# A change to a kernel

A Trainium2 kernel in raw Bass. Each change is traced through the code before it is run; then its result is given, and at the end why.

## The inputs

From the reference program:

~~~python
D_MODEL = 1024
BATCH = 1
SEQ = 256
DEPTH = 2
D_MIX = D_MODEL
HEAD_DIM = 64
A_HEADS = 6
A_DIM = A_HEADS * HEAD_DIM
IDX_HEADS = 4
IDX_DIM = 64
TOPK_MAX = 256
Q_BLOCK = 128
B_HEADS = 6
B_DK = 64
B_DV = 64
B_DIM = B_HEADS * B_DV
HGRN_CHUNK = 64
C_GROUPS = 4
C_DIM = D_MIX - A_DIM - B_DIM
C_GROUP_DIM = C_DIM // C_GROUPS
C_CHUNK = 128
ROPE_THETA = 10000.0
F_DENSE = 2816
N_EXPERTS = 8
TOP_K = 2
F_EXPERT = 3584
N_DENSE = (DEPTH + 1) // 2
N_MOE = DEPTH // 2
EPS = 1e-6
IN_WIDTHS = (A_DIM, HEAD_DIM, HEAD_DIM, IDX_HEADS * IDX_DIM, IDX_DIM, IDX_HEADS, B_HEADS * B_DK, B_HEADS * B_DK, B_HEADS * B_DV, B_HEADS * B_DV, 2 * C_DIM)
IN_DIM = sum(IN_WIDTHS)
N_MEM = 256
SC_WIDTH = D_MODEL // 2
SC_GROUPS = 8
CONV_K = 3
POOL_WIDTH = D_MODEL // 2
POOL_WINDOWS = (2, 4, 8, 16)
POOL_GROUP = POOL_WIDTH // len(POOL_WINDOWS)
EVEN_IN = 3 * SC_WIDTH + POOL_WIDTH
EVEN_MIX = SC_WIDTH + POOL_WIDTH
ML_HEADS = 4
ML_HEAD_DIM = 128
ML_WIDTH = ML_HEADS * ML_HEAD_DIM
def setup_inputs(seed=0):
    out = dict(first_inputs(seed))
    for name, value in second_inputs(seed + 1).items():
        if name != "x":
            out[name + "_2"] = value
    return out
def setup_inputs(seed=0):
    import zlib
    import numpy as np
    out = dict(_drawn_inputs(seed))
    spreads = {}
    factors = {'hgrn_out_norm': 4.284,
     'gmlp_vnorm_g': 5.027,
     'gmlp_vnorm_b': 3.792,
     'gmlp_b_s': 6.053,
     'norm_xattn_g_2': 8.0,
     'mem_norm_g_2': 5.849,
     'od_q_norm_g_2': 8.0,
     'od_kv_norm_g_2': 8.0,
     'od_ml_norm_g_2': 3.313}
    for name, (base, spread) in spreads.items():
        noise = np.random.default_rng([zlib.crc32(name.encode()), seed]).standard_normal(out[name].shape)
        drawn = base * np.exp(spread * noise) if base else spread * noise
        out[name] = __import__('jax').numpy.asarray(drawn.astype(out[name].dtype))
    for name, factor in factors.items():
        out[name] = (out[name] * factor).astype(out[name].dtype)
    return out
~~~

## The kernel

This version passes the check below. Parts that the changes do not touch are left out, as marked.

~~~python
from contextlib import ExitStack
import numpy as np
import concourse.bass as bass
from concourse import mybir
F32 = mybir.dt.float32
R32 = mybir.dt.float32r
I32 = mybir.dt.int32
U8 = mybir.dt.uint8
ALU = mybir.AluOpType
ACT = mybir.ActivationFunctionType
AX = mybir.AxisListType.X
P = 128
S = 256
# ... lines 14 to 26 left out
QKW = NOPE + ROPE_W
# ... lines 28 to 32 left out
RING = 6
# ... lines 34 to 61 left out
def chain(eng, sem):
    done = [0]
    def step(ins):
        done[0] += 1
        ins.then_inc(sem, 1)
        eng.wait_ge(sem, done[0])
    return step
def signal(eng, ins, sem, value):
    ins.then_inc(sem, 1)
    eng.wait_ge(sem, value)
# ... lines 72 to 74 left out
    at, before = 0, {}
    for name, times in events.items():
        before[name] = at
# ... lines 78 to 96 left out
def gemm_jobs(core, view, col, w, k, release, early=None):
# ... lines 98 to 112 left out
def start_job(core, sp, j):
    loads, _ = core.jobs[j]
    for off, k, w, src in loads:
        dst = core.ring[:, j % RING, off:off + k * (w[0] if isinstance(w, tuple) else w)]
        sp.dma_start(dst.rearrange('p (k w) -> p k w', k=k), src).then_inc(core.landed[j % RING], 16)
def wait_job(core, pe, j):
    pe.wait_ge(core.landed[j % RING], LOAD * (j // RING + 1))
def proj(core, name, src, waits, tiles, hi, ready=None, beside=None):
    st = dict(kind='proj', name=name, src=src, waits=waits, ready=ready, tiles=[], hi=hi, s0=core.n_split,
# ... lines 122 to 125 left out
    for view, col, w, k, ksrc, layout, evac, dst in tiles:
# ... lines 127 to 129 left out
        jobs = [(j, k0, kk, core.n_split + i) for i, (j, k0, kk) in enumerate(jobs)]
        core.n_split += len(jobs)
        st['tiles'].append(dict(t=t, jobs=jobs, w=w, k=k, ksrc=ksrc, layout=layout, evac=evac, dst=dst))
# ... lines 133 to 136 left out
def proj_pe(c, pe, st):
# ... lines 138 to 141 left out
    for tl in st['tiles']:
# ... lines 143 to 146 left out
        for j, k0, kk, s in tl['jobs']:
            pe.wait_ge(c.s['proj_lo'], s + 1)
            wh, wl = (chunks(x, kk, w) for x in (st['hi'][(s - st['s0']) % len(st['hi'])], c.ring[:, j % RING, :]))
# ... lines 150 to 172 left out
def proj_out(c, tl, half):
    w = tl['w']
    bank = c.pb[4 + 2 * (tl['t'] % 2) + half]
    if tl['layout'] == 'tok':
        return bank[:, 0:w], tl['dst'](half)
    n = w // (2 * P)
    return bank[:, 0:n * S].rearrange('p (u t) -> p u t', u=n), tl['dst'](half * n, n)
def proj_split_act(c, act, st, j, kk, w, s):
    wait_job(c, act, j)
    H = len(st['hi'])
    if s - H >= st['s0']:
# ... lines 184 to 186 left out
    act.activation(r32(st['hi'][(s - st['s0']) % H][:, 0:n]), c.ring[:, j % RING, 0:n], ACT.Copy)\
       .then_inc(c.s['proj_hi'], 1)
def proj_split_dve(c, dve, st, j, kk, w, s):
# ... lines 190 to 192 left out
    dve.tensor_tensor(r32(words), words, high(st['hi'][(s - st['s0']) % len(st['hi'])][:, 0:n]), ALU.subtract)\
       .then_inc(c.s['proj_lo'], 1)
def first_split(c, eng, st, i):
    if st is None:
        return
    if st['kind'] == 'ffn':
        (ffn_hi if eng is c.act else ffn_lo)(c, eng, st, i, 0, 0)
    else:
        j, k0, kk, s = [x for tl in st['tiles'] for x in tl['jobs']][i]
        w = st['tiles'][0]['w']
        (proj_split_act if eng is c.act else proj_split_dve)(c, eng, st, j, kk, w, s)
def proj_act(c, act, st):
    for sem, v in st['waits']:
        act.wait_ge(c.s[sem], v)
    def evacuate(tl):
        if tl['evac'] == 'copy':
            act.wait_ge(c.s['proj_done'], 2 * tl['t'] + 1)
            src, dst = proj_out(c, tl, 0)
            act.activation(dst, src, ACT.Copy).then_inc(c.s['proj_evac_a'], 1)
    before = None
    for tl in st['tiles']:
        for j, k0, kk, s in tl['jobs']:
            if s >= st['s0'] + st['presplit']:
# ... lines 216 to 220 left out
        before = tl
    evacuate(before)
def proj_dve(c, dve, st):
    def evacuate(tl):
        t, w = tl['t'], tl['w']
        if tl['evac'] == 'copy':
            dve.wait_ge(c.s['proj_done'], 2 * t + 2)
            src, dst = proj_out(c, tl, 1)
            dve.tensor_copy(dst, src).then_inc(c.s['proj_evac_b'], 1)
            return
        for half in range(2):
            dve.wait_ge(c.s['proj_done'], 2 * t + 1 + half)
            src, dst = proj_out(c, tl, half)
            if tl['evac'] == 'add':
                signal(dve, dve.tensor_tensor(dst, src, dst, ALU.add), c.s['proj_evac_' + 'ab'[half]], t + 1)
            else:
                tmp = c.tmp[:, 0:w]
                gate = c.grow[:, 0, tl['evac']:tl['evac'] + w]
                signal(dve, dve.tensor_tensor(tmp, src, gate, ALU.mult), c.s['proj_evac_' + 'ab'[half]], t + 1)
                c.vstep(dve.tensor_tensor(dst, dst, tmp, ALU.add))
    before = None
    for tl in st['tiles']:
        for j, k0, kk, s in tl['jobs']:
            if s >= st['s0'] + st['presplit']:
# ... lines 245 to 251 left out
        before = tl
# ... lines 253 to 259 left out
def norm_act(c, act, st):
# ... lines 261 to 275 left out
    for j in range(4):
        act.wait_ge(c.s['norm_turned'], 4 * k + j + 1)
        for i in range(2):
            kc = 2 * j + i
            scale, shift = st['scale'](kc), st['shift'](kc) if st['shift'] else 0.0
            o = act.activation(r32(c.hT[:, kc, :]), c.pb[j][:, i * S:i * S + S],
                               ACT.Identity if st['shift'] else ACT.Copy, bias=shift, scale=scale)
# ... lines 283 to 294 left out
        dve.tensor_scalar(c.xn[:, n, :], st['src'][:, n, :], c.rstd[:, n:n + 1], None, ALU.mult)\
# ... lines 296 to 382 left out
def ffn_sp(c, sp, st):
# ... lines 384 to 408 left out
    with sp.Fori(1, (steps - 1) // 2) as it:
        for r in (1, 0):
            i = it * 2 + (2 - r)
            for q, back in ((0, 0), (1, 0), (2, 1)):
                sp.wait_ge(c.s['ffn_gu' if q < 2 else 'ffn_down'], i * 2 + (base - 2 - 2 * back))
                par = (r + back) % 2
                ffn_load(c, sp, st, q, i - back, (j0 + 3 * par + q) % RING)
# ... lines 416 to 420 left out
def ffn_ada_sp(c, sp, st, i):
    for a, part, k in ffn_ada_parts(i):
# ... lines 423 to 426 left out
        for h, src in enumerate(ada_source(c, st['ada'], part, k)):
# ... lines 428 to 435 left out
def ffn_loop(eng, st, body):
# ... lines 437 to 443 left out
    with eng.Fori(1, steps // 2) as it:
# ... lines 445 to 449 left out
def split_hi(c, act, st, q, r, m, hi, landed, sem):
    slot = ffn_slot(st, q, r)
    landed(q, r, m)
    act.activation(r32(hi[slot]), c.ring[:, slot, :], ACT.Copy).then_inc(sem, 1)
# ... lines 454 to 523 left out
def ffn_act(c, act, st):
# ... lines 525 to 531 left out
    def copyT(n, m):
        act.wait_ge(c.s[f'ffn_turned{n}'], m + (steps * k + 1))
        act.activation(r32(c.faT[:, n, :, :]), c.pb[6 + n][:, 0:2 * P].rearrange('p (a t) -> p a t', a=2),
                       ACT.Copy).then_inc(c.s[f'ffn_T_hi{n}'], 1)
# ... lines 536 to 599 left out
def ada_job(core, layer, part, k):
    loads = [(i * D, 1, D, a.unsqueeze(1)) for i, a in enumerate(ada_source(core, layer, part, k))]
# ... lines 602 to 604 left out
def ada_add(c, dve, layer, part, k, w):
    n = ada_number(layer, part, k)
    if k == 0:
        if n:
            dve.wait_ge(c.s['ada_folded'], n // KD)
        ins = dve.tensor_scalar(c.ada[:, :], w, c.condT[:, k:k + 1], None, ALU.mult)
    else:
        dve.wait_ge(c.s['ada_sum'], n)
        ins = dve.scalar_tensor_tensor(c.ada[:, :], w, c.condT[:, k:k + 1], c.ada[:, :], ALU.mult, ALU.add)
    ins.then_inc(c.s['ada_sum'], 1)
# ... lines 615 to 622 left out
def ada_fold_rows_pe(c, pe, layer, banks):
    pe.wait_ge(c.s['ada_sum'], ada_number(layer, 2, KD))
    for i, bank in enumerate(banks):
        mm = pe.matmul(bank, c.ones[:, 0:P], c.ada[:, i * 512:i * 512 + 512], start=True, stop=True)
    mm.then_inc(c.s['ada_folded'], 1)
def ada_cols_dve(c, dve, layer, part, src):
# ... lines 629 to 631 left out
    signal(dve, dve.tensor_tensor(c.modC[:, lo:lo + 16], src, c.col2[:, bias:bias + 16], ALU.add),
# ... lines 633 to 636 left out
def ada_rows_dve(c, dve, layer, banks):
    dve.wait_ge(c.s['gate_bias'], 32 * (layer + 1))
    dve.wait_ge(c.s['ada_folded'], 3 * layer + 3)
    for i, bank in enumerate(banks):
        row = c.grow[:, i // 2, (i % 2) * 512:(i % 2) * 512 + 512]
        dve.tensor_tensor(row, row, bank, ALU.add).then_inc(c.s['ada_rows'], 1)
def gate_rows(c, act, layer):
    for g, vec in enumerate(ADA_PARTS[2]):
        act.dma_start(c.grow[:, g, :], c.t['b_ada'][layer:layer + 1, vec * D:vec * D + D]
                      .partition_broadcast(P)).then_inc(c.s['gate_bias'], 16)
def ada_dve(c, dve, st):
    dve.wait_ge(c.s['cond_ready'], 1)
    for i, j in enumerate(st['own']):
# ... lines 650 to 656 left out
def setup_act(c, act):
# ... lines 658 to 661 left out
    for i, name in enumerate(('positions', 'positions_2')):
# ... lines 663 to 670 left out
    def load(dst, src):
        act.dma_start(dst, src).then_inc(c.s['early_loaded'], 16)
# ... lines 673 to 677 left out
def setup_late_act(c, act):
    t = c.t
    def load(dst, src):
        act.dma_start(dst, src).then_inc(c.s['late_loaded'], 16)
# ... lines 682 to 690 left out
def setup_pool(c, pool):
# ... lines 692 to 716 left out
    step(pool.memset(c.AT[:, :, :, :], 0.0))
    pool.memset(c.sink[:, :], 0.0).then_inc(c.s['consts_ready'], 1)
LEVELS = (64, 32, 16, 8, 4, 2, 1)
def setup_angles(c, dve):
# ... lines 721 to 737 left out
    signal(dve, dve.tensor_scalar(c.ang[:, :], c.ang[:, :], 3.1415925, -3.1415925, ALU.min, ALU.max),
           c.s['angles_ready'], 1)
    step(dve.scalar_tensor_tensor(c.angc[:, :], c.ang[:, :], -1.0, c.ang[:, :], ALU.mult, ALU.min))
    signal(dve, dve.tensor_scalar(c.angc[:, :], c.angc[:, :], float(np.pi / 2), None, ALU.add),
           c.s['angles_ready'], 2)
def setup_columns(c, dve):
    for i, (buf, n) in enumerate(((c.col1, NCOL1), (c.col2, NCOL2))):
        dve.wait_ge(c.s['setup_turned'], i + 2)
        c.vstep(dve.tensor_copy(buf[:, 0:n], c.pb[i][:, 0:n]))
def setup_spatial(c, dve):
    for i in range(2):
        dve.wait_ge(c.s['setup_turned'], i + 4)
        c.vstep(dve.tensor_tensor(c.wsT[:, 4 * i:4 * i + 4, :], c.pb[6 + i][:, :].rearrange('p (g t) -> p g t', g=4),
                                  c.triT[:, :].unsqueeze(1).broadcast_to([P, 4, P]), ALU.mult))
def setup_masks(c, dve):
# ... lines 753 to 755 left out
    for i, b in enumerate(LEVELS):
        step(dve.tensor_scalar(c.bits[:, :], c.xor[:, :], int(np.log2(b)), None, ALU.logical_shift_right))
        step(dve.scalar_tensor_tensor(c.lmask[:, i, :], c.bits[:, :], 1.0, c.less[:, :], ALU.is_equal, ALU.mult))
    step(dve.tensor_tensor(c.lmask[:, len(LEVELS), :], c.iotaS[:, :], c.iotaT[:, :], ALU.is_equal))
# ... lines 760 to 764 left out
def setup_pe(c, pe):
# ... lines 766 to 769 left out
    for i, (buf, n) in enumerate(((c.prow1, NCOL1), (c.prow2, NCOL2))):
# ... lines 771 to 790 left out
def attend_pe(c, pe, a):
# ... lines 792 to 794 left out
    for n in range(NT):
        call, s = a['calls'][n], a['keys'](n)
        for bank, rows in enumerate(a['banks']):
            for u, i in enumerate(rows):
# ... lines 799 to 816 left out
        for out, terms in a['pv'](n):
            for x, (v, blk, m) in enumerate(terms):
                mm = pe.matmul(out, v, c.PT[:, blk * P:(blk + m) * P], start=x == 0, stop=x == len(terms) - 1)
        mm.then_inc(c.s['att_out'], 1)
def attend_dve(c, dve, a):
    H = a['heads']
    L = c.L[:, :].rearrange('p (h s) -> p h s', s=S)
    for n in range(NT):
        call, s = a['calls'][n], a['keys'](n)
        if a['mask'] is not None:
# ... lines 827 to 829 left out
        for bank, rows in enumerate(a['banks']):
            m, i = len(rows), rows[0]
            src = c.pb[bank][:, 0:m * S].rearrange('p (h s) -> p h s', s=S)[:, :, 0:s]
            if a['mask'] is None:
                c.vstep(dve.tensor_copy(L[:, i:i + m, 0:s], src))
            else:
                mask = a['mask'](n).unsqueeze(1).broadcast_to([P, m, s])
                c.vstep(dve.tensor_tensor(L[:, i:i + m, 0:s], src, mask, ALU.add))
# ... lines 838 to 844 left out
        dve.tensor_tensor(L[:, 0:H, 0:s], L[:, 0:H, 0:s], c.rsum[:, 0:H].unsqueeze(2).broadcast_to([P, H, s]),
# ... lines 846 to 858 left out
def attend_act(c, act, a):
    H = a['heads']
    for n in range(NT):
# ... lines 862 to 868 left out
        for b in range(0, call['nb'], 2):
            act.wait_ge(c.s['att_turned'], call['t0'] + b + 1)
            w = min(4, nblk - 4 * b) * P
            act.activation(c.PT[:, 4 * b * P:4 * b * P + w], c.pb[4 + b % 3][:, 0:w], ACT.Copy)\
# ... lines 873 to 875 left out
        act.activation(r32(c.hT[:, lo:hi, n * P:n * P + P]), c.pb[7][:, 0:(hi - lo) * P]
                       .rearrange('p (m t) -> p m t', t=P), ACT.Copy).then_inc(c.s['att_mix_hi'], 1)
def rotate(c, dve, x, out, heads, half, cos, sin, s1, s2):
# ... lines 879 to 883 left out
    c.vstep(dve.tensor_tensor(v1, x4, cos.unsqueeze(1).unsqueeze(1).broadcast_to(full), ALU.mult))
    c.vstep(dve.tensor_tensor(v2, x4, sin.unsqueeze(1).unsqueeze(1).broadcast_to(full), ALU.mult))
    c.vstep(dve.tensor_tensor(o4[:, :, 0, :], v1[:, :, 0, :], v2[:, :, 1, :], ALU.subtract))
    c.vstep(dve.tensor_tensor(o4[:, :, 1, :], v1[:, :, 1, :], v2[:, :, 0, :], ALU.add))
def dsa_stage(core, k, evacuated):
    c = core
    order = [0, 2, 4, 1, 3, 5]
    a = dict(heads=A_HEADS, scale=HD ** -0.5, banks=[[0, 1], [2], [3, 4], [5]],
# ... lines 892 to 894 left out
             mask=lambda n: c.sel[:, n, 0:P * (n + 1)],
# ... lines 896 to 910 left out
def dsa_dve(c, dve, st):
# ... lines 912 to 935 left out
    for n in range(NT):
# ... lines 937 to 940 left out
        for h in range(IDX_HEADS):
# ... lines 942 to 944 left out
            else:
                ins = dve.scalar_tensor_tensor(score, r, c.iw[:, n, h:h + 1], score, ALU.mult, ALU.add)
                if h < IDX_HEADS - 1:
                    c.vstep(ins)
        ins.then_inc(c.s['dsa_score'], 1)
# ... lines 950 to 953 left out
        src = score
        for r in range(TOPK // 8):
            c.vstep(dve.max(top, src))
            if r < TOPK // 8 - 1:
                c.vstep(dve.match_replace(work, top, src, TAKEN))
                src = work
        thr = c.top8[:, 7:8]
        sel, eq, pre = c.sel[:, n, 0:s], c.eq[:, 0:s], c.work[:, 0:s]
        c.vstep(dve.tensor_scalar(sel, score, thr, None, ALU.is_gt, ALU.add, accum_out=c.cnt[:, 0:1]))
        c.vstep(dve.tensor_scalar(c.cnt[:, 1:2], c.cnt[:, 0:1], -1.0, float(TOPK), ALU.mult, ALU.add))
        c.vstep(dve.tensor_scalar(eq, score, thr, None, ALU.is_equal))
        c.vstep(dve.tensor_tensor_scan(pre, c.ones[:, 0:s], eq, 0.0, ALU.mult, ALU.add))
        c.vstep(dve.scalar_tensor_tensor(eq, pre, c.cnt[:, 1:2], eq, ALU.is_le, ALU.mult))
        c.vstep(dve.tensor_tensor(sel, sel, eq, ALU.add))
        dve.tensor_scalar(sel, sel, 1.0, -NEG, ALU.subtract, ALU.mult).then_inc(c.s['dsa_sel'], 1)
    attend_dve(c, dve, st['att'])
def dsa_pool(c, pool, st):
    k = st['k']
    for buf, sem_in, sem_out, fill in ((c.score, 'dsa_score', 'dsa_causal', LOWEST), (c.sel, 'dsa_sel', 'dsa_bias', NEG)):
        for n in range(NT):
            pool.wait_ge(c.s[sem_in], 2 * k + n + 1)
            v = buf[:, n, 0:P * (n + 1)]
            pool.affine_select(out=v, in_=v, compare_op=ALU.is_ge, fill=fill, base=n * P,
                               pattern=[[-1, P * (n + 1)]], channel_multiplier=1).then_inc(c.s[sem_out], 1)
def dsa_pe(c, pe, st):
    k = st['k']
    rot = c.xn[:, :, :].rearrange('p n d -> p (n d)')
    for sem, v in st['evacuated']:
        pe.wait_ge(c.s[sem], v)
    if k == 0:
        ada_fold_cols_pe(c, pe, 0, 1, c.pb[4][:, 0:16])
    for n in range(NT):
        pe.wait_ge(c.s['dsa_rot'], 2 * k + n + 1)
        for m in range(7):
            mm = pe.transpose(c.pb[2 * n + m // 4][:, (m % 4) * P:(m % 4) * P + P],
                              rot[:, (n * 7 + m) * P:(n * 7 + m) * P + P], c.ident[:, :])
            if m in (3, 6):
                mm.then_inc(c.s['dsa_turned'], 1)
    pe.wait_ge(c.s['dsa_rT_a'], 2 * k + 2)
    pe.wait_ge(c.s['dsa_rT_b'], 2 * k + 2)
    for n in range(NT):
        s = P * (n + 1)
        for g in range(2):
            for u in range(2):
                mm = pe.matmul(c.pb[2 * n + g][:, u * S:u * S + s], c.rT[HD * g:HD * g + HD, 4 + u, n * P:n * P + P],
                               c.rT[HD * g:HD * g + HD, 6, 0:s], start=True, stop=True)
        mm.then_inc(c.s['dsa_index'], 1)
    pe.wait_ge(c.s['ada_cols'], 2 * k + 2)
    attend_pe(c, pe, st['att'])
def dsa_act(c, act, st):
    k = st['k']
    if k:
        gate_rows(c, act, k)
    for n in range(NT):
        act.wait_ge(c.s['dsa_turned'], 4 * k + 2 * n + 1)
        act.activation(c.rT[:, 0:4, n * P:n * P + P], c.pb[2 * n][:, :].rearrange('p (m t) -> p m t', t=P),
                       ACT.Copy).then_inc(c.s['dsa_rT_a'], 1)
    for n in range(NT):
        s = P * (n + 1)
        act.wait_ge(c.s['dsa_index'], 2 * k + n + 1)
        rel = c.L[:, n * 1024:n * 1024 + 1024].rearrange('p (h s) -> p h s', s=S)
        for g in range(2):
            ins = act.activation(rel[:, 2 * g:2 * g + 2, 0:s],
                                 c.pb[2 * n + g][:, :].rearrange('p (u s) -> p u s', s=S)[:, :, 0:s],
                                 ACT.Relu, scale=HD ** -0.5)
        ins.then_inc(c.s['dsa_rel'], 1)
    attend_act(c, act, st['att'])
HG_LEVELS = ['cross'] + list(LEVELS) + ['diag']
HG_GROUPS = 1 + 2 * (len(LEVELS) + 1)
HG_EXPS = len(LEVELS) + 1
def hg_groups():
    return [(lv, n) for lv in range(len(HG_LEVELS)) for n in ((1,) if lv == 0 else (0, 1))]
def hg_buffers(c):
    w = PAIRS * S
    zT = c.zT[:, :, :].rearrange('p m t -> p (m t)')
    PT = c.PT[:, :]
    b = Core()
    b.q, b.f = zT[:, 0:w], zT[:, w:2 * w]
    b.D = [zT[:, 2 * w:3 * w], zT[:, 3 * w:4 * w]]
    b.k, b.b = zT[:, 4 * w:5 * w], PT[:, 0:w]
    b.QK = [PT[:, w:2 * w], c.L[:, 1024:1024 + w]]
    b.cross = c.L[:, 0:w]
# ... lines 1036 to 1041 stand in the diff
    k = st['k']
    h = hg_buffers(c)
    for sem, v in st['evacuated']:
        dve.wait_ge(c.s[sem], v)
    def to_act(ins, sem='hg_gate'):
        ins.then_inc(c.s[sem], 1)
    to_act(magnitude(dve, h.D[0], h.f))
    if k:
        lb = COL2['hgrn_lb_logits']
        c.vstep(dve.tensor_tensor(c.lbd[:, 0:3], c.col2[:, lb:lb + 3], c.col2[:, lb + 3:lb + 6], ALU.subtract))
        c.vstep(dve.tensor_scalar(c.lbd[:, 3:6], c.lbd[:, 0:3], -1.0, None, ALU.mult))
        to_act(magnitude(dve, c.lbe[:, :], c.lbd[:, :]))
    dve.wait_ge(c.s['hg_log'], 1 if k == 0 else 4)
    c.vstep(dve.scalar_tensor_tensor(h.b, h.f, 0.0, h.D[0], ALU.min, ALU.subtract))
    if k:
        c.vstep(dve.scalar_tensor_tensor(c.lbl[:, :], c.lbd[:, :], 0.0, c.lbe[:, :], ALU.min, ALU.subtract))
    to_act(dve.tensor_tensor(h.k, h.b, h.f, ALU.subtract))
    lf = h.b
    if k:
        for p in range(PAIRS):
            v = slice(p * S, p * S + S)
            c.vstep(dve.tensor_scalar(h.D[1][:, v], h.b[:, v], c.lbd[:, p:p + 1], None, ALU.add))
        to_act(magnitude(dve, h.D[1], h.D[1]))
        for p in range(PAIRS):
            v = slice(p * S, p * S + S)
            c.vstep(dve.tensor_scalar(h.b[:, v], h.b[:, v], c.lbl[:, p:p + 1], c.lbl[:, 3 + p:4 + p], ALU.add, ALU.max))
        dve.wait_ge(c.s['hg_log'], 6)
        c.vstep(dve.tensor_tensor(h.b, h.b, h.D[1], ALU.add))
    c.vstep(dve.tensor_copy(h.D[0], lf))
    for p in range(PAIRS):
        v = slice(p * S, p * S + S)
        c.vstep(dve.tensor_tensor_scan(h.b[:, v], c.resume[:, :], h.D[0][:, v], 0.0, ALU.mult, ALU.add))
    dve.wait_ge(c.s['hg_log'], 2 if k == 0 else 5)
    b4 = h.b.rearrange('p (a c t) -> p a c t', a=PAIRS, c=4)
    n_exp = HG_EXPS * k
    def diff(lv):
        Dn = h.D[lv % 2]
        B = HG_LEVELS[lv]
        if B == 'cross':
            d4 = Dn.rearrange('p (a c t) -> p a c t', a=PAIRS, c=4)
            half = [P, PAIRS, 2, CHUNK]
            last = b4[:, :, :, CHUNK - 1:CHUNK]
            c.vstep(dve.tensor_tensor(d4[:, :, 0:2, :], b4[:, :, 0:2, :], last[:, :, 0:2, :].broadcast_to(half), ALU.subtract))
            one = [P, PAIRS, CHUNK]
            c.vstep(dve.tensor_tensor(d4[:, :, 0, :], d4[:, :, 0, :], last[:, :, 1, :].broadcast_to(one), ALU.subtract))
            c.vstep(dve.tensor_copy(d4[:, :, 2, :], b4[:, :, 2, :]))
            ins = dve.tensor_tensor(d4[:, :, 3, :], b4[:, :, 3, :], last[:, :, 2, :].broadcast_to(one), ALU.add)
        elif B == CHUNK:
            dv, bv = by_block(Dn, B), by_block(h.b, B)
            nb = S * PAIRS // (2 * B)
            c.vstep(dve.tensor_tensor(dv[:, :, 0:B], bv[:, :, 0:B], bv[:, :, B - 1:B].broadcast_to([P, nb, B]), ALU.subtract))
            ins = dve.tensor_copy(dv[:, :, B:2 * B], bv[:, :, B:2 * B])
        else:
            dv, bv = by_block(Dn, B), by_block(h.b, B)
            nb = S * PAIRS // (2 * B)
            ins = dve.tensor_tensor(dv, bv, bv[:, :, B - 1:B].broadcast_to([P, nb, 2 * B]), ALU.subtract)
        ins.then_inc(c.s['hg_diff'], 1)
    def queries_keys(lv):
        B = P if HG_LEVELS[lv] == 'cross' else HG_LEVELS[lv]
        dve.wait_ge(c.s['hg_exp'], n_exp + lv + 1)
        if lv >= 2:
            dve.wait_ge(c.s['hg_pairs'], HG_GROUPS * k + (1 + 2 * (lv - 2)))
        o, e = by_block(h.QK[lv % 2], B), by_block(h.D[lv % 2], B)
        c.vstep(dve.tensor_tensor(o[:, :, 0:B], e[:, :, 0:B], by_block(h.k, B)[:, :, 0:B], ALU.mult))
        dve.tensor_tensor(o[:, :, B:2 * B], e[:, :, B:2 * B], by_block(h.q, B)[:, :, B:2 * B], ALU.mult)\
           .then_inc(c.s['hg_QK'], 1)
    groups = hg_groups()
    def take(lv):
        for g, (glv, n) in enumerate(groups):
            if glv != lv:
                continue
# ... lines 1113 to 1125 stand in the diff
        if lv == 0:
# ... lines 1127 to 1133 stand in the diff
    dve.wait_ge(c.s['hg_square'], 2 * (k + 1))
    dve.tensor_reduce(c.hss[:, :], h.sq.rearrange('p (m v) -> p m v', v=HD), AX, ALU.add).then_inc(c.s['hg_ss'], 1)
    for n in range(NT):
        dve.wait_ge(c.s['hg_silu'], 2 * k + n + 1)
        g = c.z[:, n, Z_BG:Z_BG + 384].rearrange('p (m v) -> p m v', v=HD)
        c.vstep(dve.tensor_tensor(g, g, c.onorm[:, k, :].unsqueeze(1).broadcast_to([P, B_HEADS, HD]), ALU.mult))
    dve.wait_ge(c.s['rstd_ready'], st['rstd'])
    o3 = h.o.rearrange('p (m v) -> p m v', v=HD)
    c.vstep(dve.tensor_tensor(o3, o3, c.hrstd[:, :].unsqueeze(2).broadcast_to([P, NT * B_HEADS, HD]), ALU.mult))
    for n in range(NT):
        dve.tensor_tensor(c.mix[:, n, 384:768], h.o[:, n * 384:n * 384 + 384], c.z[:, n, Z_BG:Z_BG + 384], ALU.mult)\
           .then_inc(c.s['mix_ready'], 1)
def hgrn_act(c, act, st):
    k = st['k']
    h = hg_buffers(c)
    def log_one_plus(buf, n_in, n_out):
        act.wait_ge(c.s['hg_gate'], n_in)
        signal(act, act.activation(buf, buf, ACT.Exp, scale=-1.0), c.s['hg_log_e'], c.n_log_e + 1)
        c.n_log_e += 1
        act.activation(buf, buf, ACT.Ln, bias=1.0).then_inc(c.s['hg_log'], 1)
    g0, l0 = (0, 0) if k == 0 else (2, 2)
    log_one_plus(h.D[0], g0 + 1, l0 + 1)
    if k:
        log_one_plus(c.lbe[:, :], g0 + 2, l0 + 2)
        act.wait_ge(c.s['hg_gate'], g0 + 3)
        for p in range(PAIRS):
            v = slice(p * S, p * S + S)
            ins = act.activation(h.k[:, v], h.k[:, v], ACT.Exp, bias=c.lbl[:, p:p + 1])
        ins.then_inc(c.s['hg_log'], 1)
        log_one_plus(h.D[1], g0 + 4, l0 + 4)
    else:
        act.wait_ge(c.s['hg_gate'], 2)
        act.activation(h.k, h.k, ACT.Exp).then_inc(c.s['hg_log'], 1)
    for lv in range(HG_EXPS):
        B = P if HG_LEVELS[lv] == 'cross' else HG_LEVELS[lv]
        act.wait_ge(c.s['hg_diff'], HG_EXPS * k + lv + 1)
# ... lines 1170 to 1175 stand in the diff
        signal(act, act.activation(o, c.pb[n][:, 0:384], ACT.Copy), c.s['hg_o'], 2 * k + n + 1)
        act.activation(h.sq[:, n * 384:n * 384 + 384], o, ACT.Square).then_inc(c.s['hg_square'], 1)
def hgrn_pool(c, pool, st):
    pool.wait_ge(c.s['hg_ss'], st['k'] + 1)
    c.pstep(pool.tensor_scalar(c.hms[:, :], c.hss[:, :], 1.0 / HD, EPS, ALU.mult, ALU.add))
    pool.tensor_tensor(c.hrstd[:, :], c.hms[:, :], c.neghalf[:, 0:NT * B_HEADS], ALU.pow).then_inc(c.s['rstd_ready'], 1)
def hgrn_pe(c, pe, st):
    k = st['k']
    h = hg_buffers(c)
    for g, (lv, n) in enumerate(hg_groups()):
        if lv < HG_EXPS:
            pe.wait_ge(c.s['hg_QK'], HG_EXPS * k + lv + 1)
            keys = queries = h.QK[lv % 2]
# ... lines 1189 to 1195 stand in the diff
        for par in range(2):
            half = slice(HD * par, HD * par + HD)
            for p in range(PAIRS):
                mm = pe.matmul(c.pb[2 * (g % 4) + par][:, p * P:p * P + P],
# ... lines 1200 to 1206 stand in the diff
            out = c.pb[n][:, hd * HD:hd * HD + HD]
            v = slice(Z_BI + hd * HD, Z_BI + hd * HD + HD)
            mm = pe.matmul(out, c.AT[:, n, i, :], c.z[:, n, v], start=True, stop=n == 0)
            if n:
                mm = pe.matmul(out, h.cross[:, i * P:i * P + P], c.z[:, 0, v], start=False, stop=True)
        mm.then_inc(c.s['hg_out'], 1)
def gmlp_act(c, act, st):
    k = st['k']
    for n in range(NT):
        uv = c.z[:, n, Z_UV:Z_UV + 512]
        act.activation(uv, uv, ACT.Gelu).then_inc(c.s['gm_gelu'], 1)
    for n in range(NT):
        act.wait_ge(c.s['gm_centred'], 2 * k + n + 1)
        act.activation(c.L[:, 0:256], c.z[:, n, Z_UV + 256:Z_UV + 512], ACT.Square,
                       accum_out=c.gss[:, n:n + 1]).then_inc(c.s['gm_ss'], 1)
        act.wait_ge(c.s['gm_ss'], 2 * k + n + 1)
    for n in range(NT):
        g = c.z[:, n, Z_BG:Z_BG + 384]
        act.activation(g, g, ACT.Silu).then_inc(c.s['hg_silu'], 1)
def gmlp_pool(c, pool, st):
    k = st['k']
    pool.wait_ge(c.s['gm_ss'], 2 * (k + 1))
    c.pstep(pool.tensor_scalar(c.gms[:, :], c.gss[:, :], 1.0 / 256, EPS, ALU.mult, ALU.add))
    pool.tensor_tensor(c.grstd[:, :], c.gms[:, :], c.neghalf[:, 0:NT], ALU.pow).then_inc(c.s['rstd_ready'], 1)
def gmlp_dve(c, dve, st):
    k = st['k']
    for sem, v in st['evacuated']:
        dve.wait_ge(c.s[sem], v)
    for n in range(NT):
        v = c.z[:, n, Z_UV + 256:Z_UV + 512]
        dve.wait_ge(c.s['gm_gelu'], 2 * k + n + 1)
        c.vstep(dve.tensor_reduce(c.gsum[:, n:n + 1], v, AX, ALU.add))
        c.vstep(dve.tensor_scalar(c.gsum[:, n:n + 1], c.gsum[:, n:n + 1], 1.0 / 256, None, ALU.mult))
        signal(dve, dve.tensor_scalar(v, v, c.gsum[:, n:n + 1], None, ALU.subtract), c.s['gm_centred'], 2 * k + n + 1)
    dve.wait_ge(c.s['rstd_ready'], st['rstd'])
    for n in range(NT):
        v = c.z[:, n, Z_UV + 256:Z_UV + 512]
        c.vstep(dve.scalar_tensor_tensor(v, v, c.grstd[:, n:n + 1], c.vng[:, k, :], ALU.mult, ALU.mult))
        dve.tensor_tensor(v, v, c.vnb[:, k, :], ALU.add).then_inc(c.s['gm_v'], 1)
    for n in range(NT):
        dve.wait_ge(c.s['gm_mixed'], 2 * k + n + 1)
        for g in range(4):
            bs = COL2['gmlp_b_s'] + 4 * k + g
            u = c.z[:, n, Z_UV + 64 * g:Z_UV + 64 * g + 64]
            ins = dve.scalar_tensor_tensor(c.mix[:, n, 768 + 64 * g:832 + 64 * g], c.pb[2 + n][:, 64 * g:64 * g + 64],
                                           c.col2[:, bs:bs + 1], u, ALU.add, ALU.mult)
        ins.then_inc(c.s['mix_ready'], 1)
def gmlp_pe(c, pe, st):
    k = st['k']
    pe.wait_ge(c.s['att_mixT'], 2 * (k + 1))
    for n in range(NT):
        pe.wait_ge(c.s['gm_v'], 2 * k + n + 1)
        for g in range(4):
            at = Z_UV + 256 + 64 * g
            mm = pe.matmul(c.pb[2 + n][:, 64 * g:64 * g + 64], c.wsT[:, 4 * k + g, :], c.z[:, n, at:at + 64],
                           start=True, stop=True)
        mm.then_inc(c.s['gm_mixed'], 1)
    ada_fold_rows_pe(c, pe, k, [bank[:, :] for bank in c.pb[4:8]])
def turn_stage(core, k, chunks, ready):
    st = dict(kind='turn', k=k, ready=ready, banks=[chunks[i:i + 2] for i in range(0, len(chunks), 2)],
              b0=core.turn['b'])
    core.turn['b'] += len(st['banks'])
    return st
def turn_pe(c, pe, st):
    for sem, v in st['ready']:
        pe.wait_ge(c.s[sem], v)
    for b, chunks in enumerate(st['banks']):
        for i, ch in enumerate(chunks):
            for n in range(NT):
                mm = pe.transpose(c.pb[b][:, i * S + n * P:i * S + n * P + P], c.mix[:, n, ch * P:ch * P + P], c.ident[:, :])
        mm.then_inc(c.s['turned'], 1)
def turn_act(c, act, st):
    for b, chunks in enumerate(st['banks']):
        m = len(chunks)
        act.wait_ge(c.s['turned'], st['b0'] + b + 1)
        act.activation(r32(c.hT[:, chunks[0]:chunks[0] + m, :]), c.pb[b][:, 0:m * S].rearrange('p (m t) -> p m t', t=S),
                       ACT.Copy).then_inc(c.s['turn_hi'], 1)
def turn_dve(c, dve, st):
    for b, chunks in enumerate(st['banks']):
        m = len(chunks)
# ... lines 1287 to 1293 left out
def even_dve(c, dve, st):
# ... lines 1295 to 1309 left out
    for g, w in enumerate(POOL_WINDOWS):
# ... lines 1311 to 1333 left out
def xa_stage(core, ready):
    c = core
    a = dict(heads=XA_HEADS, scale=XA_D ** -0.5, banks=[[0, 1], [2, 3]], keys=lambda n: S,
             q=lambda i, n: c.zT[:, i, n * P:n * P + P], k=lambda i, n: c.zT[:, 8 + i, :], mask=None,
# ... lines 1338 to 1353 left out
def mlstm_dve(c, dve, st):
# ... lines 1355 to 1373 left out
    signal(dve, dve.tensor_copy(c.gcols[:, :], c.pb[1][:, 0:4 * H]), c.s['ml_vector'], ML_VECTOR['cols'] + 1)
    w = c.PT[:, 0:3 * H * P].rearrange('p (x h t) -> p x h t', x=3, h=H)
    for x, (m, n) in enumerate(ML_TILES):
        for h in range(H):
            row = c.pb[2 + h // 2][:, (h % 2) * S + n * P:(h % 2) * S + n * P + P]
            a = c.gcols[:, m * H + h:m * H + h + 1]
            if m == n:
                ins = dve.scalar_tensor_tensor(w[:, x, h, :], row, a, c.maskK[:, :], ALU.add, ALU.min)
            else:
                ins = dve.tensor_scalar(w[:, x, h, :], row, a, 0.0, ALU.add, ALU.min)
        ins.then_inc(c.s['ml_vector'], 1)
# ... lines 1385 to 1395 left out
    for n in range(NT):
        bank = c.pb[0 if n == 0 else 7]
        out = c.mix[:, n, 0:512].rearrange('p (h v) -> p h v', h=H)
        c.vstep(dve.tensor_tensor(out, bank[:, :].rearrange('p (h v) -> p h v', h=H),
                                  c.mden[:, n * H:n * H + H].unsqueeze(2).broadcast_to([P, H, P]), ALU.mult))
# ... lines 1401 to 1409 left out
    for n in range(NT):
        out = c.mix[:, n, 0:512].rearrange('p (h v) -> p h v', h=H)
        c.vstep(dve.tensor_tensor(out, out, c.mrstd[:, n * H:n * H + H].unsqueeze(2).broadcast_to([P, H, P]), ALU.mult))
# ... lines 1413 to 1416 left out
def mlstm_act(c, act, st):
    r = c.grows
    act.wait_ge(c.s['ml_vector'], ML_VECTOR['abs'] + 1)
    signal(act, act.activation(r[:, 2, :], r[:, 2, :], ACT.Exp, scale=-1.0), c.s['ml_scalar'], ML_SCALAR['log'] + 1)
# ... lines 1421 to 1434 left out
def mlstm_pe(c, pe, st):
# ... lines 1436 to 1442 left out
    for x, (m, n) in enumerate(ML_TILES):
# ... lines 1444 to 1448 left out
    for i, row in enumerate((4, 6)):
# ... lines 1450 to 1457 left out
    for n in range(NT):
        pe.wait_ge(c.s['ml_vector'], ML_VECTOR['sw'] + (1 if n == 0 else 3))
        bank = c.pb[0 if n == 0 else 7]
        for h in range(H):
            xs = [x for x, (_, nn) in enumerate(ML_TILES) if nn == n]
            for i, x in enumerate(xs):
# ... lines 1464 to 1467 left out
            for i, x in enumerate(xs):
# ... lines 1469 to 1473 left out
def mla_in_act(c, act, st):
    for i, (at, m) in enumerate(LATENTS):
# ... lines 1476 to 1479 left out
def mla_in_pool(c, pool, st):
    pool.wait_ge(c.s['la_ss'], 4)
    for i, (_, m) in enumerate(LATENTS):
# ... lines 1483 to 1485 left out
def mla_in_dve(c, dve, st):
    dve.wait_ge(c.s['rstd_ready'], st['rstd'])
    for i, (at, m) in enumerate(LATENTS):
# ... lines 1489 to 1508 left out
def mla_stage(core, ready):
    c = core
    a = dict(heads=MLA_HEADS, scale=QKW ** -0.5, banks=[[0, 1], [2, 3], [4, 5], [6, 7]],
             keys=lambda n: P * (n + 1),
             q=lambda i, n: c.zT[0:QKW, i, n * P:n * P + P], k=lambda i, n: c.zT[0:QKW, 8 + i, 0:P * (n + 1)],
             mask=lambda n: c.maskQ2[:, P - n * P:2 * P], mask_ready=lambda n: [],
# ... lines 1515 to 1519 left out
def mla_dve(c, dve, st):
# ... lines 1521 to 1523 left out
    for n in range(NT):
# ... lines 1525 to 1527 left out
        kr = c.z[:, n, OD_KR:OD_KR + ROPE_W].unsqueeze(1)
        rotate(c, dve, kr, kr, 1, ROPE_W // 2, cos, sin, c.PT[:, 0:32], c.PT[:, 256:288])
        c.vstep(dve.tensor_copy(kcat[:, n, :, NOPE:QKW], kr.broadcast_to([P, MLA_HEADS, ROPE_W])))
# ... lines 1531 to 1534 left out
def mla_evacuate(c, eng, par):
    for b in range(par, 8, 2):
        n, what, h0 = b // 4, (b // 2) % 2, 4 * (b % 2)
        eng.wait_ge(c.s['la_T'], b + 1)
        src = c.pb[b][0:QKW, :].rearrange('p (h t) -> p h t', h=4)
        dst = c.zT[0:QKW, 8 * what + h0:8 * what + h0 + 4, n * P:n * P + P]
        ins = eng.tensor_copy(dst, src) if par else eng.activation(dst, src, ACT.Copy)
        ins.then_inc(c.s['la_T_' + 'ab'[par]], 1)
# ... lines 1543 to 1578 left out
def moe_load(c, sp, q, e, i, m, slot, sem):
    w = c.ring[:, slot, :]
    if q < 2:
        w = w.rearrange('p (k s n) -> p k s n', k=4, s=2)
        for s, view in enumerate((c.moe_gate, c.moe_up)):
# ... lines 1584 to 1619 left out
def overflow(c, eng, run):
    eng.wait_ge(c.s['me_count'], 1)
    most = eng.value_load(c.count[0:1, 0:1], min_val=0, max_val=S)
    with eng.If(most > P):
# ... lines 1624 to 1636 left out
def moe_experts(eng, expert):
    with eng.Fori(0, (N_EXP - 2) // 2) as pair:
# ... lines 1639 to 1642 left out
def moe_body_loop(eng, body, extra, next_extra, end):
    def expert(e, m0, half, known):
        last = known == N_EXP - 1
        with eng.Fori(1, GATHER_STEP // 2) as it:
# ... lines 1647 to 1658 left out
    moe_experts(eng, expert)
# ... lines 1660 to 1749 left out
def moe_pe(c, pe, st):
# ... lines 1751 to 1753 left out
    for n in range(NT):
        for i, h in enumerate((c.hL, c.hT)):
# ... lines 1756 to 1769 left out
    for i, buf in enumerate((c.slots, c.gates)):
# ... lines 1771 to 1792 left out
def moe_pass_act(c, act, st, p):
    E = moe_sems(c, p)
    def take_gather(e, half, g, src):
        act.wait_ge(E['gathered'], e * 4 + (g + 1 + moe_before(p, 'gathered')))
        for i in range(2):
            kc = 2 * g + i
            ins = act.activation(r32(c.hTe[half][:, kc, :]), src[:, i * P:i * P + P], ACT.Identity,
                                 bias=c.modC[:, 16 + kc:17 + kc], scale=c.modA[:, 8 + kc:9 + kc])
        ins.then_inc(E['hTa'], 1)
# ... lines 1802 to 1809 left out
    def body(r, m, ahead, extra):
# ... lines 1811 to 1817 left out
        act.activation(r32(c.faT[:, 0, :, :]), c.pb[7][:, 0:2 * P].rearrange('p (a t) -> p a t', a=2), ACT.Copy)\
# ... lines 1819 to 1822 left out
    def take_sum(e, known=None):
        act.wait_ge(E['down'], (e + 1) * MOE_STEPS + moe_before(p, 'down'))
        for h in range(2):
            ins = act.activation(c.ye[:, h * 512:h * 512 + 512], c.pb[4 + h][:, :], ACT.Copy)
        ins.then_inc(E['ye'], 1)
# ... lines 1828 to 1838 left out
def moe_pass_dve(c, dve, st, p):
    E = moe_sems(c, p)
    def one_hot(e1):
        for n in range(NT):
            ins = dve.tensor_tensor(c.onehot[:, n, :], c.slotF2[:, p * P:p * P + P],
                                    c.slots[:, n, bass.ds(e1 - 1, 1)].broadcast_to([P, P]), ALU.is_equal)
        ins.then_inc(E['onehot'], 1)
    def take_gather(e, half, g, src):
        dve.wait_ge(E['hTa'], e * 4 + (g + 1 + moe_before(p, 'hTa')))
        hTe, hLe = c.hTe[half], c.hLe[half]
        for i in range(2):
            kc = 2 * g + i
            ins = dve.tensor_scalar(hLe[:, kc, :], src[:, i * P:i * P + P], c.modA[:, 8 + kc:9 + kc],
                                    c.modC[:, 16 + kc:17 + kc], ALU.mult, ALU.add)
        signal(dve, ins, E['hLe_sum'], e * 4 + (g + 1 + moe_before(p, 'hLe_sum')))
# ... lines 1854 to 1887 left out
def moe_dve(c, dve, st):
# ... lines 1889 to 1902 left out
    signal(dve, dve.tensor_scalar(c.mexp[:, :], c.mexp[:, :], 0.0, None, ALU.min), c.s['mo_vector'], MO_VECTOR['logit_less'] + 1)
# ... lines 1904 to 1916 left out
    signal(dve, dve.tensor_scalar(c.slots[:, :, :], c.slots[:, :, :], 1.0, None, ALU.subtract), c.s['mo_vector'], MO_VECTOR['slots'] + 1)
    dve.wait_ge(c.s['mo_tensor'], MO_TENSOR['rows'] + 1)
    dve.tensor_copy(c.mrows[:, :, :], c.pb[2][0:N_EXP, :].rearrange('p (a t) -> p a t', a=2)).then_inc(c.s['mo_vector'], 1)
    for b in range(8):
        dve.wait_ge(c.s['mo_tensor'], MO_TENSOR['spread'] + b + 1)
        dst = (c.slotsB, c.gatesB)[b // 4][:, 2 * (b % 4):2 * (b % 4) + 2, :]
        signal(dve, dve.tensor_copy(dst, c.pb[4 + b % 4][:, :].rearrange('p (e t) -> p e t', e=2)),
# ... lines 1924 to 1937 left out
def make_plan(c):
# ... lines 1939 to 1951 left out
    def norm(src, scale, shift=None, waits=None, mod=0):
# ... lines 1953 to 1958 left out
    def tok(view, lo, hi, dst, k=KD, ksrc=0, evac='copy'):
        return [(view, a, min(512, hi - a), k, ksrc, 'tok', evac,
                 (lambda n, a=a: dst(n, a - lo, min(512, hi - a)))) for a in range(lo, hi, 512)]
# ... lines 1962 to 2002 left out
    for l in range(2):
# ... lines 2004 to 2008 left out
        else:
            v = rows_view(t['od_w_in_2'][0])
            dst = lambda n, off, w: c.z[:, n, off:off + w]
            p = add(proj(c, 'od_in', c.hsplit, [], feat(v, 0, 1024, 0) + tok(v, 1024, 2728, dst), c.hi_in, h))
# ... lines 2013 to 2024 left out
        dst = lambda n, off, w: c.z[:, n, off:off + w]
        add(proj(c, 'xa_kv', c.hsplit, [], feat(v, 0, 512, 8) + tok(v, 512, 1024, dst), c.hi_in, h))
# ... lines 2027 to 2036 left out
    for i, st in enumerate(st for st in stages if st['kind'] in POOL and st['kind'] != 'dsa'):
        st['rstd'] = i + 1
    last_tile = None
    for st, after in zip(stages, stages[1:]):
# ... lines 2041 to 2047 left out
def build(nc, tensors, out, stop=None):
    c = Core()
    c.t = tensors
    with ExitStack() as ctx:
# ... lines 2052 to 2062 left out
        c.pb = [ctx.enter_context(nc.psum_tensor(f'bank{i}', [P, 512], F32)) for i in range(8)]
# ... lines 2064 to 2077 left out
        c.AT = shared('AT', [P, NT, B_HEADS, P])
# ... lines 2079 to 2093 left out
        c.lmask = sb('lmask', [P, len(LEVELS) + 1, P], U8)
# ... lines 2095 to 2129 left out
        c.hLe = [a[:, 0:KD * P].rearrange('p (k t) -> p k t', k=KD)
                 for a in (c.AT[:, :, :, :].rearrange('p n h t -> p (n h t)'), c.ada)]
# ... lines 2132 to 2220 left out
DVE = dict(ada=ada_dve, norm=norm_dve, proj=proj_dve, dsa=dsa_dve, gmlp=gmlp_dve, hgrn=hgrn_dve, turn=turn_dve,
           ffn=ffn_dve, moe=moe_dve, even=even_dve, xa=xa_dve, mlstm=mlstm_dve, mla_in=mla_in_dve, mla=mla_dve,
           final=final_dve)
# ... lines 2224 to 2238 left out
~~~

## The check

Each version is built for the chip and then run in the instruction-level simulator with its race detector on. The run must end, and the outputs must be finite and agree with the reference within bounds. A version can fail by a data race, a semaphore race, a deadlock, NaN or inf, wrong values, a read of memory that it has not written, or a refusal by the build. The simulator fills memory that was never written with NaN and refuses most reads of bytes that still belong to an earlier tile. The race detector takes semaphore waits and drains, with what follows from them, as order. Queue order serves between TensorE's matmuls and transposes, except in the row-tile case below; on another engine it does not order a compute instruction's write after an earlier compute instruction's read, whatever the distance. It also counts as data races, when nothing orders them, two engines on one PSUM bank and 32-partition quadrant, reads included; two matmuls from different row tiles of one tiling mode into one bank and quadrant; and two Pool instructions in which different Q7 cores both read or both write the same 16 partitions, the cores being counted from each operand's start partition. A wait on an engine's compute instruction covers its earlier compute instructions. Most reads of SBUF or PSUM bytes last written under another tensor's name are refused, padding included.

## Change 1, to the kernel above

~~~diff
--- before.py
+++ after.py
@@ -1036,6 +1036,29 @@
     b.o = c.xn[:, 0, 0:w]
     b.sq = c.xn[:, 1, 0:w]
     return b
+HG_PLAIN = 5
+def hgrn_taken(c, eng, k, g):
+    if g < HG_PLAIN:
+        eng.wait_ge(c.s['hg_copied'], HG_PLAIN * k + g + 1)
+    else:
+        eng.wait_ge(c.s['hg_taken'], (HG_GROUPS - HG_PLAIN) * k + (g - HG_PLAIN) + 1)
+def hgrn_copy_act(c, act, k, lv):
+    h = hg_buffers(c)
+    for g, (glv, n) in enumerate(hg_groups()):
+        if glv != lv:
+            continue
+        act.wait_ge(c.s['hg_pairs'], HG_GROUPS * k + g + 1)
+        for par in range(2):
+            src = c.pb[2 * (g % 4) + par][:, 0:3 * P].rearrange('p (m t) -> p m t', t=P)
+            if lv == 0:
+                dst = h.cross[:, par * 3 * P:(par + 1) * 3 * P].rearrange('p (m t) -> p m t', t=P)
+                ins = act.activation(dst, src, ACT.Copy)
+            else:
+                B = HG_LEVELS[lv]
+                for s0 in range(0, P, 2 * B):
+                    ins = act.activation(c.AT[s0:s0 + B, n, 3 * par:3 * par + 3, s0 + B:s0 + 2 * B],
+                                         src[s0:s0 + B, :, s0 + B:s0 + 2 * B], ACT.Copy)
+        ins.then_inc(c.s['hg_copied'], 1)
 def by_block(ap, B):
     return ap.rearrange('p (b t) -> p b t', t=2 * B)
 def hgrn_dve(c, dve, st):
@@ -1113,13 +1136,9 @@
             dve.wait_ge(c.s['hg_pairs'], HG_GROUPS * k + g + 1)
             for par in range(2):
                 src = c.pb[2 * (g % 4) + par][:, 0:3 * P].rearrange('p (m t) -> p m t', t=P)
-                if lv == 0:
-                    dst = h.cross[:, par * 3 * P:(par + 1) * 3 * P].rearrange('p (m t) -> p m t', t=P)
-                    ins = dve.tensor_copy(dst, src)
-                else:
-                    mask = c.lmask[:, lv - 1, :].unsqueeze(1).broadcast_to([P, 3, P])
-                    ins = dve.copy_predicated(c.AT[:, n, 3 * par:3 * par + 3, :], mask, src)
-            signal(dve, ins, c.s['hg_taken'], HG_GROUPS * k + g + 1)
+                mask = c.lmask[:, lv - 1, :].unsqueeze(1).broadcast_to([P, 3, P])
+                ins = dve.copy_predicated(c.AT[:, n, 3 * par:3 * par + 3, :], mask, src)
+            signal(dve, ins, c.s['hg_taken'], (HG_GROUPS - HG_PLAIN) * k + (g - HG_PLAIN) + 1)
     diff(0)
     for lv in range(HG_EXPS):
         queries_keys(lv)
@@ -1127,7 +1146,7 @@
             ada_rows_dve(c, dve, k, [bank[:, :] for bank in c.pb[4:8]])
         if lv + 1 < HG_EXPS:
             diff(lv + 1)
-        if lv:
+        if lv > 3:
             take(lv - 1)
     take(HG_EXPS - 1)
     take(HG_EXPS)
@@ -1170,6 +1189,8 @@
         v = by_block(h.D[lv % 2], B)
         act.activation(v[:, :, 0:B], v[:, :, 0:B], ACT.Exp, scale=-1.0)
         act.activation(v[:, :, B:2 * B], v[:, :, B:2 * B], ACT.Exp).then_inc(c.s['hg_exp'], 1)
+        if 2 <= lv < 5:
+            hgrn_copy_act(c, act, k, lv - 2)
     for n in range(NT):
         act.wait_ge(c.s['hg_out'], 2 * k + n + 1)
         o = h.o[:, n * 384:n * 384 + 384]
@@ -1189,7 +1210,7 @@
         else:
             keys, queries = h.k, h.q
         if g >= 4:
-            pe.wait_ge(c.s['hg_taken'], HG_GROUPS * k + g - 3)
+            hgrn_taken(c, pe, k, g - 4)
         elif g == 2:
             pe.wait_ge(c.s['ada_rows'], 4 * (k + 1))
         m = 0 if lv == 0 else n
@@ -1200,7 +1221,7 @@
                                keys[half, p * S + m * P:p * S + m * P + P],
                                queries[half, p * S + n * P:p * S + n * P + P], start=True, stop=True)
         mm.then_inc(c.s['hg_pairs'], 1)
-    pe.wait_ge(c.s['hg_taken'], HG_GROUPS * (k + 1))
+    hgrn_taken(c, pe, k, HG_GROUPS - 1)
     for n in range(NT):
         for hd in range(B_HEADS):
             i = 3 * (hd % 2) + hd // 2
~~~

### Trace

1. The diff, hunk by hunk.
 - Hunk 1: adds `HG_PLAIN = 5`, `hgrn_taken` (waits on `hg_copied` or `hg_taken`) and `hgrn_copy_act`, in which ScalarE reads banks `2*(g%4)+par` and writes `h.cross` or blocks of `c.AT`, then increments `hg_copied`.
 - Hunk 2: the DVE `take` loses its `lv == 0` branch; its `hg_taken` values are rebased to 12 per layer.
 - Hunk 3: `if lv:` becomes `if lv > 3:`, so the DVE takes start at level 3.
 - Hunk 4: ScalarE calls `hgrn_copy_act(c, act, k, lv - 2)` after the exponentials of lv 2, 3 and 4.
 - Hunk 5: the TensorE wait before a bank is reused becomes `hgrn_taken(c, pe, k, g - 4)`.
 - Hunk 6: the final TensorE wait becomes `hgrn_taken(c, pe, k, 16)`.

2. Group numbering. `HG_LEVELS` is cross, 64, 32, 16, 8, 4, 2, 1, diag. `hg_groups()` gives g0 = (0,1); g1, g2 = level 1 with n=0,1; g3, g4 = level 2; g5, g6 = level 3; up to g15, g16 = diag. That is 17 groups, matching `HG_GROUPS = 1 + 2*8`. The plain groups g0 to g4 are exactly levels 0 to 2, so `HG_PLAIN = 5` is right. DVE takes 12 groups; for g16 the signal value is 12k + 12, and the last PE wait asks for the same. The counts close.

3. Do the plain copies cover the masked elements? The mask for level B is `(xor >> log2(B)) == 1` times `less`. For B = 64 that is partitions 0:64, columns 64:128; the loop has the single trip s0 = 0 and writes `AT[0:64, n, .., 64:128]`. For B = 32, s0 = 0 and 64 give `AT[0:32, .., 32:64]` and `AT[64:96, .., 96:128]`. The rest of AT stays at `pool.memset(c.AT..., 0.0)` or the older contents, as a predicated copy would leave it. The definition of `less` is left out; keys lie on partitions and queries on columns, so the key-before-query half is the consistent reading. Input and output start partitions are 0 or 64. ScalarE may read PSUM and write SBUF as fp32. The operands close.

4. Is there a cycle of waits? ScalarE at lv 2 waits `hg_pairs` ≥ 1 (k=0), which needs only QK of level 0. At lv 3 it waits for 2 and 3. g2 waits for `ada_rows`, which DVE issues under `if lv == 0:`. At lv 4 it waits for 4 and 5: g3 needs QK(2), which DVE forms after `hg_exp` ≥ 3 and `hg_pairs` ≥ 1; g4 needs `hg_copied` ≥ 1, from the copy after exp 2. DVE at `queries_keys(4)` needs `hg_exp` ≥ 5 and `hg_pairs` ≥ 5; exp 4 precedes the level 2 copy, and g4 needs only QK(2) and that first copy. Nothing waits backwards.

5. PSUM banks. g4 rewrites banks 0 and 1 after `hg_copied` ≥ 1. g5 rewrites 2, 3 after ≥ 2; g8 rewrites 0, 1 after ≥ 5; g9 rewrites 2, 3 after `hg_taken` ≥ 1, which is g5. Each reuse waits for the reader of the same bank pair. A ScalarE copy of g3 reads banks 6 and 7 while a DVE take of g5 reads 2 and 3, so those two do not share a bank. This closes.

6. `h.cross` is `c.L[:, 0:768]` and `h.QK[1]` starts at column 1024, so the cross copy does not meet the DVE's QK writes. The final PE matmul reads `h.cross` after waits that include `hg_copied` ≥ 1. This closes.

7. AT now has two writers. ScalarE writes level 1 and 2 blocks; DVE writes `c.AT[:, n, 3 * par:3 * par + 3, :]` with `copy_predicated`, whose output pattern spans all 128 partitions and all 128 columns of slice n. Is the ScalarE write of g3 (n=0) ordered before the DVE write of g5 (n=0)?
 - DVE at lv = 4 runs `queries_keys(4)`, `diff(5)`, then `take(3)`.
 - The waits DVE has made by then: `hg_exp` ≥ 5, `hg_pairs` ≥ 5, and in the take `hg_pairs` ≥ 6, for k=0.
 - `hg_exp` = 5 is incremented by the lv 4 exponential, which stands before `hgrn_copy_act(..., 2)` in the ScalarE program. It covers the copies of levels 0 and 1 only, those being earlier on that engine.
 - `hg_pairs` = 6 is g5 on PE, whose wait is `hgrn_taken(c, pe, k, 1)`, meaning `hg_copied` ≥ 2. That covers g0 and g1, not g3, which needs ≥ 4.
 - PE asks for `hg_copied` ≥ 4 first at g7 and ≥ 5 at g8, both after g5 and g6.
 So nothing orders the copy of g3 before or after the DVE take of g5.

8. Test of the overlap: g3 with par 0 writes `AT[0:32, 0, 0:3, 32:64]`; the DVE take of g5 with par 0 names `AT[:, 0, 0:3, :]`, which contains it. The same holds for g4 (needs `hg_copied` ≥ 5) against g6, whose `hg_pairs` ≥ 7 brings `hg_copied` ≥ 3 only. The level 16 mask is zero on the level 32 block, so the values would not differ if unselected elements are left untouched; but the access pattern of the predicated write does name those bytes. ScalarE and VectorE are independent streams ordered only by semaphores, as the Trainium skill's architecture overview states, so two unordered writes to overlapping patterns stand.

9. Does a later level repair it? `take(4)` runs at lv = 5 with `hg_pairs` ≥ 8, for which PE has waited `hg_copied` ≥ 4; g7 against g3 is ordered. g8 needs ≥ 5 and is ordered with g4. The exposure is confined to `take(3)`. In the earlier version all AT writes in these levels came from DVE, each followed by `signal`, so this gap is new.

10. Remaining places. The final PE wait for `hg_taken` 12(k+1) follows PE's own `hg_copied` ≥ 5, so the reads of AT see both writers. `hg_copied` must exist in `c.s`; the creation of semaphores is left out. The copies within ScalarE go to disjoint blocks, and the increment on the last one covers the earlier ones.

11. Weighing: counts, mask shapes, bank reuse and liveness all close. The unordered AT writes of ScalarE (g3, g4) and DVE (g5, g6) exist on every schedule by the printed waits. A detector that goes by patterns reports them as a data race; only one that follows the predicate element by element would not. The forecast is a data race on AT, first met in `take(3)` of the first layer's HGRN stage.

Verdict before the run: it fails with a data race (chance of passing: 13 in 100).

### Result

The version failed with a data race.

~~~text
RaceCondition: Single-core race (core 0)
WRITE(AT) without proper synchronization with prior op WRITE(AT) which is Activation instruction #111, but this WRITE is only synchronized with Activation instructions through #110.
Prior Instruction I-10801 : ACT Activation wait:S[hg_pairs]>=4 out=[dt.float32@AT_set+32:[[1536, 32], [128, 3], [1, 32]]] in=[dt.float32@bank6_set+32:[[512, 32], [128, 3], [1, 32]], 0, 1, 0] func=ActivationFunctionType.Copy 
Current Instruction I-13627 : DVE CopyPredicated wait:S[hg_pairs]>=6 out=[dt.float32@AT_set:[[1536, 128], [1, 384]]] in=[dt.uint8@lmask_set+256:[[1024, 128], [0, 3], [1, 128]], dt.float32@bank2_set:[[512, 128], [1, 384]]] 
~~~

## Trying a fix

Step 7 found it: I-10801, ScalarE #111, is g3's `bank6` copy to AT; I-13627 is g5's `bank2` take, ordered only through #110, the last exponential before that copy. The moved `take(3)` needs `hg_copied` ≥ 5(k+1) first; one wait there also covers g4 against g6.

~~~diff
--- before.py
+++ after.py
@@ -1147,4 +1147,6 @@
         if lv + 1 < HG_EXPS:
             diff(lv + 1)
+        if lv == 4:
+            dve.wait_ge(c.s['hg_copied'], HG_PLAIN * (k + 1))
         if lv > 3:
             take(lv - 1)
~~~

All five ScalarE copies of a layer now finish before VectorE's first predicated write, and later takes follow in order. The wait closes no cycle: g4 needs QK(2) and `hg_copied` of g0, and the fifth exponential needs `diff(4)`, all issued earlier. The count per layer is exactly five. What remains is a second race hidden behind this one, perhaps in the next layer or in left-out users of AT or L; that seems unlikely. Chance of passing: 90 in 100.

The patched version passed the check.

The run confirms that one wait before `take(3)` orders both pairs of writes; the patched version was not run on a chip. The patch's text calls `take(3)` moved, but it stands at `lv == 4` before and after the change; what moved, to ScalarE, is the takes of levels 0 to 2. The patch cures the fault. It orders one pair more than needed: the take of g5 now waits for the copy of g4 too, which writes the other slice n. That g4 and g6 alone would have raced was not run separately. No other place to mend shows in the printed lines.

## Why change 1 failed

The deciding rule is the check's: two writes from different engines whose access patterns share bytes must be ordered by semaphore waits or drains, or by what follows from them. The Trainium skill's architecture overview says that engines run in parallel and are ordered only by semaphores. Before the change these writes all came from VectorE, each group closed by `signal`. The masks select disjoint blocks; whether a predicated write leaves unselected bytes untouched on the chip is not settled here, so harm there is unclear (not run).

The trace in hindsight. The forecast was right. Step 7 decided it, together with the overlap in step 8; both hold. The result settles the doubt that step 11 left: the detector goes by the output pattern, not by the mask. The g4 against g6 pair of step 8 is not named in the message; by the printed waits it stands as well, and the patched version covers it. Step 3 inferred the half kept by `less`, whose definition is left out, and step 10 left open whether `hg_copied` is created among the left-out lines; the passing run supports both.

To carry over. When part of a series of writes to one buffer moves to another engine, check that each remaining write that shares bytes with a moved one is ordered against it, directly or through other waits, taking a predicated write at its whole output pattern.
